# A change to a kernel

A Trainium2 kernel in raw Bass. Each change is traced through the code before it is run; then its result is given, and at the end why.

## The inputs

From the reference program:

~~~python
D_MODEL = 1024
BATCH = 1
SEQ = 1024
DEPTH = 1
DEC_BATCH = 8
DEC_SEQ = 4
PAST_LEN = 8192
PAGE_SIZE = 128
D_CONV = D_MODEL // 2
D_POOL = D_MODEL - D_CONV
D_MIX = D_CONV + D_POOL
CONV_WIDTH = 31
CONV_CTX = CONV_WIDTH - 1
CONV_HEADS = 8
POOL_WINDOWS = (2, 4, 8, 16)
N_POOL_GROUPS = len(POOL_WINDOWS)
POOL_GROUP = D_POOL // N_POOL_GROUPS
POOL_CTX = max(POOL_WINDOWS) - 1
N_MEM = 256
X_HEADS = 4
X_HEAD_DIM = D_MODEL // X_HEADS
D_FF = 4 * D_MODEL
LN_EPS = 1e-5
DN_ALPHA = (2.0 * DEPTH) ** 0.25
DN_BETA = (8.0 * DEPTH) ** -0.25
kernel_name = "hybrid_conv_pool_xattn_decoder_step"
_drawn_inputs = setup_inputs
def setup_inputs(seed: int = 0) -> dict:
    key = jax.random.key(seed)
    ks = iter(jax.random.split(key, 40))
    nrm = lambda shape, scale: jax.random.normal(next(ks), shape, jnp.float32) * scale
    d_in = 2 * D_CONV + D_POOL
    return {
        "x_prompt": nrm((BATCH, SEQ, D_MODEL), 1.0),
        "x_sample": nrm((DEC_BATCH, DEC_SEQ, D_MODEL), 1.0),
        "mem_prompt": nrm((BATCH, N_MEM, D_MODEL), 1.0),
        "cache_mem_k": nrm((DEPTH, DEC_BATCH, N_MEM, X_HEADS, X_HEAD_DIM), 1.0),
        "cache_mem_v": nrm((DEPTH, DEC_BATCH, N_MEM, X_HEADS, X_HEAD_DIM), DN_BETA),
        "state_conv": nrm((DEPTH, DEC_BATCH, CONV_CTX, D_CONV), 0.5),
        "state_pool": nrm((DEPTH, DEC_BATCH, POOL_CTX, D_POOL), 1.0),
        "w_in": nrm((DEPTH, D_MODEL, d_in), D_MODEL ** -0.5),
        "b_in": nrm((DEPTH, d_in), 0.02),
        "conv_w": nrm((DEPTH, CONV_WIDTH, D_CONV), CONV_WIDTH ** -0.5),
        "conv_b": nrm((DEPTH, D_CONV), 0.02),
        "gn_g": 1.0 + nrm((DEPTH, D_CONV), 0.02),
        "gn_b": nrm((DEPTH, D_CONV), 0.02),
        "pool_w": nrm((DEPTH, N_POOL_GROUPS, POOL_GROUP, POOL_GROUP), POOL_GROUP ** -0.5),
        "pool_scale": 1.0 + nrm((DEPTH, D_POOL), 0.1),
        "w_out": nrm((DEPTH, D_MIX, D_MODEL), D_MIX ** -0.5 * DN_BETA),
        "ln1_g": 1.0 + nrm((DEPTH, D_MODEL), 0.02),
        "ln1_b": nrm((DEPTH, D_MODEL), 0.02),
        "xq_w": nrm((DEPTH, D_MODEL, D_MODEL), D_MODEL ** -0.5),
        "xk_w": nrm((DEPTH, D_MODEL, D_MODEL), D_MODEL ** -0.5),
        "xv_w": nrm((DEPTH, D_MODEL, D_MODEL), D_MODEL ** -0.5 * DN_BETA),
        "xo_w": nrm((DEPTH, D_MODEL, D_MODEL), D_MODEL ** -0.5 * DN_BETA),
        "ln2_g": 1.0 + nrm((DEPTH, D_MODEL), 0.02),
        "ln2_b": nrm((DEPTH, D_MODEL), 0.02),
        "w1": nrm((DEPTH, D_MODEL, D_FF), D_MODEL ** -0.5),
        "b1": nrm((DEPTH, D_FF), 0.02),
        "w2": nrm((DEPTH, D_FF, D_MODEL), D_FF ** -0.5 * DN_BETA),
        "b2": nrm((DEPTH, D_MODEL), 0.02),
        "ln3_g": 1.0 + nrm((DEPTH, D_MODEL), 0.02),
        "ln3_b": nrm((DEPTH, D_MODEL), 0.02),
    }
def setup_inputs(seed=0):
    import zlib
    import numpy as np
    out = dict(_drawn_inputs(seed))
    spreads = {}
    factors = {'b_in': 2.689,
     'conv_b': 6.293,
     'gn_g': 21.4,
     'gn_b': 22.128,
     'ln1_g': 2.729,
     'ln1_b': 2.741,
     'ln2_g': 2.706,
     'ln2_b': 2.747,
     'b1': 4.62,
     'b2': 18.826,
     'ln3_g': 7.581,
     'ln3_b': 8.015,
     'pool_scale': 3.84}
    for name, (base, spread) in spreads.items():
        noise = np.random.default_rng([zlib.crc32(name.encode()), seed]).standard_normal(out[name].shape)
        drawn = base * np.exp(spread * noise) if base else spread * noise
        out[name] = __import__('jax').numpy.asarray(drawn.astype(out[name].dtype))
    for name, factor in factors.items():
        out[name] = (out[name] * factor).astype(out[name].dtype)
    return out
~~~

## The kernel

This version passes the check below. Parts that the changes do not touch are left out, as marked.

~~~python
from contextlib import ExitStack
import concourse.bass as bass
from concourse import mybir
P = 128
D = 1024
NB = D // P
TP = 1024
SB, ST = 8, 4
TS = SB * ST
T = TP + TS
D_CONV = 512
CB = D_CONV // P
PB = 4
TAPS = 31
CTX = TAPS - 1
WINDOWS = (2, 4, 8, 16)
PCTX = 15
NMEM = 256
# ... lines 19 to 21 left out
GB = FF // P // FFG
# ... lines 23 to 25 left out
CHUNKS = ((0, 384), (384, 768), (768, 1056))
# ... lines 27 to 29 left out
PIECES += [(slice(k, k + 4), *c) for c in CHUNKS[1:] for k in range(0, NB, 4)]
SLAB = NB * P
EXT = TP + CTX
DEXT = ST + CTX
# ... lines 34 to 40 stand in the diff
COLS = {}
_at = 0
for _name, _n in (("conv_w", CB * TAPS), ("b_in", 12), ("conv_b", 4), ("gn_g", 4), ("gn_b", 4), ("pool_scale", 4),
                  ("ln1_g", 8), ("ln1_b", 8), ("ln2_g", 8), ("ln2_b", 8), ("ln3_g", 8), ("ln3_b", 8),
# ... lines 45 to 50 left out
SIX = {b: 1 for b in range(6)}
LN_MEAN = {6: 2, 7: 1}
def times(n, banks):
    return {b: n * k for b, k in banks.items()}
# ... lines 55 to 62 stand in the diff
          ("T2", SIX, ())]
for _g in range(FFG):
    STAGES += [(f"W1{_g}", *LINEAR), (f"W2{_g}", *LINEAR)]
STAGES += [("C3", LN_MEAN, ()), ("T3", SIX, ())]
FREED, FILLED = {}, {}
_n, _f = {b: 0 for b in range(8)}, {b: 0 for b in range(8)}
for _name, _uses, _silent in STAGES:
    FREED[_name], FILLED[_name] = dict(_n), dict(_f)
# ... lines 71 to 73 left out
def decoder_step(nc, xT, memT, slabs, pool_w, params, consts, conv_state, pool_state, dec_kv,
# ... lines 75 to 78 left out
    AX = mybir.AxisListType.X
# ... lines 80 to 83 left out
    O_Q = O_XL + NB * T * 4
    O_W = O_Q + NB * BLK * 4
    O_KV = O_W + 6 * SLAB * 4
    O_S = O_KV + 32768
    O_PAR = O_S + 4 * T * 4
    O_CON = O_PAR + -(-NPAR // 8) * 32
    O_SMALL = O_CON + NCONST * 4
    def at(name, shape, dt, offset):
        return nc.alloc_sbuf_tensor_at(name, shape, dt, offset=offset)
# ... lines 93 to 96 left out
    qf = at("mix_full", [P, NB, BLK], f32, O_Q)
    mem = at("mem", [P, 2, NB, NMEM], f32r, O_KV + 16384)
    memf = at("mem_full", [P, 2, NB, NMEM], f32, O_KV + 16384)
    raw = at("w_raw", [P, 2, SLAB], f32, O_W)
    raw_slots = [raw[:, b, :].rearrange("p (a n) -> p a n", a=2) for b in range(2)]
    wh = at("w_high", [P, 2, SLAB], f32r, O_W + 2 * SLAB * 4)
    wl = at("w_low", [P, 2, SLAB], f32r, O_W + 4 * SLAB * 4)
    kh = at("k_high", [P, NB, NMEM], f32r, O_KV)
    kl = at("k_low", [P, NB, NMEM], f32r, O_KV + 8192)
# ... lines 106 to 112 stand in the diff
    pth = at("prob_t_high", [P, 2, 4, 2 * P], f32r, O_S + 8192)
    ptl = at("prob_t_low", [P, 2, 4, 2 * P], f32r, O_XH)
    qz = at("dec_q", [P, NB, SB, HEADS * ST], f32, O_XH + 2 * T * 4)
    dkv = at("dec_kv", [P, RING, D], f32, O_XH + 3 * T * 4)
# ... lines 117 to 123 stand in the diff
    par = at("params", [P, NPAR], f32, O_PAR)
    con = at("consts", [P, NCONST], f32, O_CON)
    small = at("small", [P, 80], f32, O_SMALL)
    ones = at("ones", [P, 1], f32, O_SMALL + 320)
    poolw = qf[:, CB - 1, BLK - PB * P:BLK]
    inv128, inv64, ident = con[:, 0:P], con[:, P:2 * P], con[:, 2 * P:3 * P]
    def col(name, i=0, n=1):
        c = COLS[name] + i
        return par[:, c:c + n] if isinstance(c, int) else par[:, bass.ds(c, n)]
    ps = [ctx.enter_context(nc.psum_tensor(f"bank{b}", [P, 512], f32)) for b in range(6)]
    conv_sum = ctx.enter_context(nc.psum_tensor("conv_sum", [P, TP], f32))
    ps += [conv_sum[:, b * 512:(b + 1) * 512] for b in range(2)]
    sems = {}
    def sem(name):
        if name not in sems:
            sems[name] = ctx.enter_context(nc.semaphore(name))
        return sems[name]
    full = [sem(f"bank_full{b}") for b in range(8)]
    free = [sem(f"bank_free{b}") for b in range(8)]
    split_done, used = sem("split_done"), sem("slab_used")
    class Own:
        def __init__(self, eng, name):
            self.eng, self.sem, self.n = eng, sem(name), 0
        def done(self, ins):
            ins.then_inc(self.sem, 1)
            self.n += 1
            return self.n
        def wait(self, n=None):
            self.eng.wait_ge(self.sem, self.n if n is None else n)
        def link(self, ins):
            self.done(ins)
            self.wait()
    def conv_dec(i):
        return qf[:, i, EXT:EXT + SB * DEXT].rearrange("p (b n) -> p b n", b=SB)
    def pool_dec(g):
        return qf[:, CB + g, PEXT:PEXT + SB * DPEXT].rearrange("p (b n) -> p b n", b=SB)
    def by_request(ap):
        return ap.rearrange("p (b n) -> p b n", b=SB)
    def over_blocks(ap, n=NB):
        return ap.unsqueeze(1).broadcast_to([P, n, ap.shape[-1]])
    def slab_arrived(eng, stage, n, p, c, i, last=2):
        b = 3 * p + c
        if c == last:
            eng.wait_ge(used, n + 1)
        else:
            eng.wait_ge(full[b], FILLED[stage][b] + i + 1)
        return b
    def halves(w, p):
        return w[:, p, :].rearrange("p (a n) -> p a n", a=2)
# ... lines 173 to 175 left out
    def _(sp):
        def load(n, p):
            sp.dma_start(raw[:, p, :], slabs[bass.ds(n, 1)].rearrange("a p n -> p (a n)")).then_inc(sem(f"raw_in{p}"), 16)
# ... lines 179 to 197 left out
        def loads(lo, hi):
            with sp.Fori(lo // 2, hi // 2) as i:
                for p in range(2):
                    sp.wait_ge(split_done, 2 * i + p - 1)
                    load(2 * i + p, p)
        loads(2, S_K)
        for n in range(S_K, S_E1):
            k = (n - S_K) % 4
            if n < S_K + 2:
                sp.wait_ge(split_done, n - 1)
# ... lines 208 to 214 stand in the diff
                sp.wait_ge(sem("dec_used"), n - RING + 1)
            sp.dma_start(dkv[:, n % RING, :], dec_kv[n]).then_inc(sem(f"dec_in{n % RING}"), 16)
        loads(S_XO + 4, NSLAB)
        for c, (a, z) in enumerate(CHUNKS):
            for h in range(2):
                sp.wait_ge(sem("x_norm"), NB * (6 + c) + 4 * (h + 1))
                f = slice(4 * h, 4 * h + 4)
                sp.dma_start(yT[:, f, a:z], xf[:, f, a:z]).then_inc(sem("y_out"), 16)
        sp.wait_ge(sem("y_out"), 96)
        sp.wait_ge(sem("k_out"), 16)
        sp.wait_ge(sem("v_out"), 16)
        for i in range(CB):
            sp.wait_ge(sem(f"conv_out{i}"), 32)
        for g in range(PB):
            sp.wait_ge(sem(f"pool_out{g}"), 32)
# ... lines 230 to 235 stand in the diff
        def split(n, p, turn, own=0):
            pool.wait_ge(sem(f"raw_in{p}"), 16 * (turn + 1 - own // 4))
            if not (isinstance(n, int) and n < 2):
# ... lines 239 to 245 stand in the diff
                for p in range(2):
                    split(2 * i + p, p, i, MEM_SLABS if lo >= S_E1 else 0)
        def restore(b):
            pool.tensor_tensor(xf[:, b, :], xh[:, b, :].bitcast(f32), xl[:, b, :].bitcast(f32), ALU.add)\
                .then_inc(sem("x_restored"), 1)
        def square_sum(n, *blocks):
            scr = s3 if n == 3 else s
# ... lines 253 to 281 stand in the diff
            restore(b)
        split(31, 1, 15, MEM_SLABS)
        splits(32, 34)
        split(34, 0, 17, MEM_SLABS)
        pool.wait_ge(sem("gn_n"), CB)
        pool.memset(inv64, 1.0 / D).then_inc(sem("inv_d_set"), 1)
# ... lines 288 to 300 left out
        pool.wait_ge(used, S_XQ + 8)
# ... lines 302 to 334 left out
    def _(pe):
        def take(b, n):
            if not (isinstance(n, int) and n == 0):
                pe.wait_ge(free[b], n)
# ... lines 339 to 342 left out
        def slab_chunk(stage, p, c, i, parts, a, z, ready, signal):
            b = 3 * p + c
            take(b, FREED[stage][b] + i)
            for k in range(NB):
# ... lines 347 to 349 left out
                high, low = parts(k, a, z)
                last = product(ps[b][:, 0:z - a], wh[:, p, w], wl[:, p, w], high, low, k == 0, k == NB - 1)
            last.then_inc(signal, 1)
        def slab(stage, n, p, i, parts, chunks=CHUNKS, ready=None, after=None):
# ... lines 354 to 358 left out
        def pair_by_chunks(stage, n0, ready):
            for c, (a, z) in enumerate(CHUNKS):
                for p in range(2):
                    if c == 0:
                        pe.wait_ge(split_done, n0 + p + 1)
# ... lines 364 to 368 left out
        def x_parts(k, a, z):
# ... lines 370 to 372 left out
        def pairs(stage, n0, lo, hi, parts, chunks=CHUNKS, ready=None):
            with pe.Fori(lo, hi) as i:
                for p in range(2):
                    slab(stage, n0 + 2 * i + p, p, i, parts, chunks, ready)
        def first_pair(stage, n0, parts, chunks=CHUNKS, ready=None):
            for p in range(2):
                slab(stage, n0 + p, p, 0, parts, chunks, ready if p == 0 else None)
        def x_ready(c, k):
# ... lines 381 to 389 stand in the diff
                pe.wait_ge(sem("split_half"), 2 * i + p + 1)
                take(3 * p, FREED["K"][3 * p] + i)
                for k in range(NB):
                    if k == 4:
                        pe.wait_ge(split_done, S_K + 2 * i + p + 1)
# ... lines 395 to 406 stand in the diff
                if z > TP:
                    last = pe.matmul(ps[b][:, zp - a:z - a], w, pool_dec(g)[:, :, PCTX:DPEXT], start=True, stop=True)
                last.then_inc(full[b], 1)
        for i in range(4):
            for p in range(2):
                pe.wait_ge(sem("split_half"), S_V - S_K + 2 * i + p + 1)
                for mt in range(2):
# ... lines 414 to 419 stand in the diff
                        if mt == 0 and k == 2:
                            pe.wait_ge(split_done, S_V + 2 * i + p + 1)
                        w = slice(k * 256, (k + 1) * 256)
                        last = product(ps[b][:, o:o + 256], mem[:, 0, 4 * p + k, m], mem[:, 1, 4 * p + k, m],
                                       wh[:, p, w], wl[:, p, w], p == 0 and k == 0, p == 1 and k == 3)
                    if mt == 1:
# ... lines 426 to 438 stand in the diff
                    if after and m == 1:
                        after(c)
        def gn_means(i):
            for c, (a, z) in enumerate(CHUNKS):
# ... lines 443 to 445 left out
                pe.matmul(ps[b][:, 0:z - a], inv64, qf[:, i, a:z], start=True, stop=True).then_inc(full[b], 1)
        def gn_variances(i):
# ... lines 448 to 455 left out
            if i == CB - 1:
                last.then_inc(full[6], 1)
        def gn_spread(i):
            for c, (a, z) in enumerate(CHUNKS):
                u = 3 * i + c
                b = 6 + u % 2
# ... lines 462 to 469 stand in the diff
            gn_means(i)
        half_slab("E1", S_E1 + 2, 0, 2, CB)
        for i in range(CB):
            gn_variances(i)
        half_slab("E1", S_E1 + 3, 1, 3, CB, blocks=(0,))
        pe.wait_ge(sem("gn_select"), 1)
# ... lines 476 to 479 left out
        def ln_pivot(n):
            pe.wait_ge(sem("ln_y"), n)
            for c, (a, z) in enumerate(CHUNKS):
                b = 6 + c % 2
                take(b, FREED[f"C{n}"][b] + c // 2)
                pe.matmul(ps[b][:, 0:z - a], inv128, xf[:, 0, a:z], start=True, stop=True).then_inc(full[b], 1)
        def ln_stats(n, c):
            a, z = CHUNKS[c]
            src = s3 if n == 3 else s
            pe.wait_ge(sem("inv_d_set"), 1)
            pe.wait_ge(sem("ln_d7"), 3 * (n - 1) + c + 1)
            take(c, FREED[f"T{n}"][c])
            pe.matmul(ps[c][:, 0:z - a], inv64, src[:, 0, a:z], start=True, stop=False)
            pe.matmul(ps[c][:, 0:z - a], inv64, xf[:, NB - 1, a:z], start=False, stop=True).then_inc(full[c], 1)
            pe.wait_ge(sem("ln_sq7"), 3 * (n - 1) + c + 1)
# ... lines 495 to 502 stand in the diff
        half_slab("E2", S_E2 + 3, 1, 3, 0, after=lambda c: ln_stats(1, c - 1) if c else None)
        ln_stats(1, 2)
        def x_normed(n):
            def ready(c, k):
# ... lines 507 to 510 left out
        def scores(t):
            for h in range(HEADS):
# ... lines 513 to 516 left out
                for k in range(2):
                    f = 2 * h + k
                    tok = slice(t * P, (t + 1) * P)
# ... lines 520 to 546 left out
        pe.wait_ge(sem("kv_low"), 2)
# ... lines 548 to 641 left out
    def _(act):
        own = Own(act, "act_own")
        for i, (f, a, z) in enumerate(PIECES):
            act.wait_ge(sem(f"x_in{i}"), 16)
            act.copy(xh[:, f, a:z], xf[:, f, a:z]).then_inc(sem("x_high"), 1)
# ... lines 647 to 669 stand in the diff
                if z > TP:
                    own.done(ins)
                    ins = act.activation(pool_dec(g)[:, :, PCTX:DPEXT], by_request(ps[b][:, zp - a:z - a]),
                                         ACT.Identity, bias=col("b_in", 2 * CB + g))
# ... lines 674 to 682 stand in the diff
        def slab_high(n):
            p, k, turn = n % 2, (n - S_K) % 4, (n - S_K) // 4
            before = S_K // 2 if k < 2 else 0
            act.wait_ge(sem(f"raw_in{k}"), 16 * (before + turn + 1))
# ... lines 687 to 722 stand in the diff
        for i in range(CB):
            act.wait_ge(sem("gn_d"), 3 * (i + 1))
            act.activation(qf[:, i, T:2 * T], qf[:, i, 0:T], ACT.Square).then_inc(sem("gn_sq"), 1)
        act.wait_ge(full[6], FILLED["GV"][6] + 1)
        act.activation(s[0:GROWS, 0, 0:CHUNKS[0][1]], ps[6][0:GROWS, 0:CHUNKS[0][1]], ACT.Sqrt, bias=par[0:GROWS, COLS["eps"]:COLS["eps"] + 1])\
            .then_inc(free[6], 1)
        for i in range(CB):
            act.wait_ge(sem("gn_n"), i + 1)
            act.activation(qf[:, i, T:2 * T], qf[:, i, 0:T], ACT.Silu, scale=col("gn_g", i), bias=col("gn_b", i))\
                .then_inc(sem("gn_out"), 1)
            act.wait_ge(sem("gn_out"), i + 1)
            act.copy(q[:, i, 0, :], qf[:, i, T:2 * T]).then_inc(sem("mix_high"), 1)
        def ln(n, scr):
# ... lines 736 to 741 stand in the diff
                if j >= 2:
                    act.wait_ge(sem("ln_sq_used"), (NB - 2) * (n - 1) + j - 1)
                act.activation(scr[:, 3 if j else 1, :], xf[:, j, :], ACT.Square).then_inc(sem("ln_sq"), 1)
            act.wait_ge(sem("ln_sq_used"), (NB - 2) * n)
# ... lines 746 to 749 left out
            def mean_square(c):
                a, z = CHUNKS[c]
                act.wait_ge(full[c], FILLED[f"T{n}"][c] + 1)
                act.activation(scr[:, 0, a:z], ps[c][:, 0:z - a], ACT.Square).then_inc(sem("ln_mean_sq"), 1)
                if n == 3:
                    act.wait_ge(full[3 + c], FILLED["T3"][3 + c] + 1)
                    act.copy(scr[:, 1, a:z], ps[c][:, 0:z - a]).then_inc(sem("ln_mean_kept"), 1)
            def std(c):
                a, z = CHUNKS[c]
                act.wait_ge(sem("ln_var"), 3 * (n - 1) + c + 1)
                act.activation(scr[:, 2, a:z], scr[:, 2, a:z], ACT.Sqrt, bias=col("eps")).then_inc(sem("ln_std"), 1)
            def affine(c, half):
                a, z = CHUNKS[c]
                for j in range(4 * half, 4 * half + 5):
                    if j < 4 * half + 4:
# ... lines 765 to 768 left out
                        act.activation(xf[:, j, a:z], xf[:, j, a:z], ACT.Identity, scale=col(f"ln{n}_g", j),
                                       bias=col(f"ln{n}_b", j)).then_inc(sem("x_norm"), 1)
# ... lines 771 to 791 left out
        def prob_exp(t):
            for h in range(HEADS):
# ... lines 794 to 799 left out
                ins = act.activation(prob[:, t % 2, h * NMEM:(h + 1) * NMEM], ps[b][:, (h % 2) * NMEM:(h % 2 + 1) * NMEM],
# ... lines 801 to 864 left out
        for g in range(FFG):
            stage, n0 = f"W1{g}", S_FF + g * 2 * GB
            for i in range(GB // 2):
                for p in range(2):
                    j = 2 * i + p
                    for c, (a, z) in enumerate(CHUNKS):
                        done = 24 * g + 3 * j + c
# ... lines 872 to 880 left out
    def _(dve):
        own = Own(dve, "dve_own")
        stt, tt, ts = dve.scalar_tensor_tensor, dve.tensor_tensor, dve.tensor_scalar
        for i, (f, a, z) in enumerate(PIECES):
            dve.wait_ge(sem("x_high"), i + 1)
            tt(xl[:, f, a:z], xf[:, f, a:z], xh[:, f, a:z].bitcast(f32), ALU.subtract).then_inc(sem("x_low"), 1)
        dve.wait_ge(sem("mem_high"), 1)
        tt(mem[:, 1], memf[:, 1], mem[:, 0].bitcast(f32), ALU.subtract).then_inc(sem("mem_low"), 1)
        dve.wait_ge(sem("const_in"), 32)
        dve.wait_ge(sem("pad_done"), 2)
        def tap(i, k):
            u, w = qf[:, i, k:k + TP], col("conv_w", TAPS * i + k)
            if k == 0:
                dve.wait_ge(sem("u_done"), 2 * (i + 1))
                return ts(conv_sum[:], u, w, col("conv_b", i), ALU.mult, ALU.add)
            out = qf[:, i, 0:TP] if k == TAPS - 1 else conv_sum[:]
            return stt(out, u, w, conv_sum[:], ALU.mult, ALU.add)
# ... lines 898 to 910 stand in the diff
            if hi == TAPS:
# ... lines 912 to 953 stand in the diff
            for c, (a, z) in enumerate(CHUNKS):
                b = 3 * m + c
                if b == 5:
                    dve.wait_ge(used, S_E1 + turn + 1)
                else:
                    dve.wait_ge(full[b], FILLED["E1"][b] + turn + 1)
# ... lines 960 to 967 stand in the diff
                b = 6 + u % 2
                dve.wait_ge(full[b], FILLED["GM"][b] + u // 2 + 1)
# ... lines 970 to 981 stand in the diff
        e1_join(5)
        dve.wait_ge(free[6], FREED["GV"][6] + 1)
        dve.reciprocal(s[0:GROWS, 0, 0:CHUNKS[0][1]], s[0:GROWS, 0, 0:CHUNKS[0][1]]).then_inc(sem("gn_rstd"), 1)
        e1_join(6)
        for i in range(CB):
            for c, (a, z) in enumerate(CHUNKS):
                u = 3 * i + c
                b = 6 + u % 2
                dve.wait_ge(full[b], FILLED["GT"][b] + u // 2 + 1)
                tt(qf[:, i, a:z], qf[:, i, a:z], ps[b][:, 0:z - a], ALU.mult).then_inc(free[b], 1)
            for u in (3 * i + 1, 3 * i + 2):
                dve.wait_ge(free[6 + u % 2], FREED["GT"][6 + u % 2] + u // 2 + 1)
            dve.sem_inc(sem("gn_n"), 1)
        for i in range(CB):
            dve.wait_ge(sem("mix_high"), 3 * PB + i + 1)
            tt(q[:, i, 1, :], qf[:, i, T:2 * T], q[:, i, 0, :].bitcast(f32), ALU.subtract).then_inc(sem("mix_low"), 1)
        e1_join(7)
        dve.wait_ge(sem("k_out"), 16)
        tt(kl[:], kf[:], kh[:].bitcast(f32), ALU.subtract).then_inc(sem("kv_low"), 1)
# ... lines 1001 to 1003 left out
        tt(vl[:], vf[:], vh[:].bitcast(f32), ALU.subtract).then_inc(sem("kv_low"), 1)
# ... lines 1005 to 1015 left out
        def ln_last(n, scr, join):
# ... lines 1017 to 1031 left out
            def centre(c, h):
# ... lines 1033 to 1035 left out
                ins = tt(x4, x4, over_blocks(ps[c][:, 0:z - a], 4), ALU.subtract)
# ... lines 1037 to 1116 left out
        def normalise(t):
            for j in range(2):
# ... lines 1119 to 1121 left out
                for h in (2 * j, 2 * j + 1):
                    head = prob[:, t % 2, h * NMEM:(h + 1) * NMEM]
# ... lines 1124 to 1134 left out
        def o_low(i, hh):
            for j in range(2):
                b = 6 + j
                dve.wait_ge(sem("o_high"), 2 * (2 * i + hh) + j + 1)
                f, tok = 4 * hh + 2 * j, slice(2 * P * i, 2 * P * (i + 1))
# ... lines 1140 to 1183 left out
        for g in range(FFG):
            n0 = S_FF + g * 2 * GB
            for j in range(GB):
                p = j % 2
                for c, (a, z) in enumerate(CHUNKS):
                    done = 24 * g + 3 * j + c
# ... lines 1190 to 1209 left out
def kernel(x_prompt, x_sample, mem_prompt, cache_mem_k, cache_mem_v, state_conv, state_pool,
# ... lines 1211 to 1219 left out
    def blocks(w, k=NB):
        w = np.asarray(w)
        return w.reshape(k, P, -1, P).transpose(2, 1, 0, 3).reshape(-1, P, k * P)
    def paired(w):
# ... lines 1224 to 1237 stand in the diff
        cols.append(np.asarray(v[0]).reshape(-1, P).T)
    ramp = np.array([[1.0 / min(t + 1, w) for t in range(16)] for w in WINDOWS], np.float32).reshape(1, -1)
    fixed = [np.repeat(ramp, P, 0), np.full((P, 1), EPS, np.float32),
             np.pad(np.repeat(np.eye(2, dtype=np.float32) / 64, 64, 0), ((0, 0), (GROWS - 2, GROWS - 2)))]
# ... lines 1242 to 1261 left out
    for name, shape in outs.items():
# ... lines 1263 to 1274 left out
~~~

## The check

Each version is built for the chip and then run in the instruction-level simulator with its race detector on. The run must end, and the outputs must be finite and agree with the reference within bounds. A version can fail by a data race, a semaphore race, a deadlock, NaN or inf, wrong values, a read of memory that it has not written, or a refusal by the build. The simulator fills memory that was never written with NaN and refuses most reads of bytes that still belong to an earlier tile.

## Change 1, to the kernel above

~~~diff
--- before.py
+++ after.py
@@ -34,7 +34,9 @@
 PEXT = TP + PCTX
 DPEXT = ST + PCTX
 BLK = 2 * T
-S_A, S_P, S_K, S_V, S_E1, S_E2, S_XQ, S_XO, S_FF = 0, 8, 12, 20, 28, 32, 36, 44, 52
+S_IN, S_K, S_V, S_E1, S_E2, S_XQ, S_XO, S_FF = 0, 12, 20, 28, 32, 36, 44, 52
+VALUE, GATE, POOLED = (0, 2, 6, 10), (1, 3, 7, 11), (9, 8, 5, 4)
+POOL_BANKS = (2, 5, 0, 3)
 MEM_SLABS = S_E1 - S_K
 NSLAB = S_FF + FFG * 2 * GB
 GROWS = 3 * 2 * CB
@@ -55,8 +57,8 @@
 LINEAR = (times(4, SIX), (2, 5))
 ONE_BANK = ({0: 4, 3: 4}, (0, 3))
 HALVES = (times(4, SIX), (5,))
-STAGES = [("A", *LINEAR), ("P", times(2, SIX), (2, 5)), ("K", *ONE_BANK), ("PM", times(2, SIX), ()),
-          ("V", {0: 1, 1: 1, 3: 1, 4: 1}, (3, 4)), ("E1", *HALVES), ("GM", {6: 6, 7: 6}, ()), ("GV", {6: 1}, ()), ("GT", {6: 6, 7: 6}, ()),
+STAGES = [("IN", times(6, SIX), (2, 5)), ("K", *ONE_BANK), ("V", {0: 1, 1: 1, 3: 1, 4: 1}, (3, 4)),
+          ("PM", {b: 3 for b in POOL_BANKS}, ()), ("E1", *HALVES), ("GM", {6: 6, 7: 6}, ()), ("GV", {6: 1}, ()), ("GT", {6: 6, 7: 6}, ()),
           ("E2", *HALVES), ("C1", LN_MEAN, ()), ("T1", SIX, ()),
           ("XQ", *LINEAR), ("ATT", {0: 4, 1: 4, 2: 4, 3: 4, 4: 8, 5: 8, 6: 8, 7: 8}, ()),
           ("DEC", {0: 6, 1: 6, 2: 3, 3: 2, 4: 4, 5: 4, 6: 4, 7: 4}, tuple(range(8))), ("XO", *LINEAR), ("C2", LN_MEAN, ()),
@@ -106,7 +108,7 @@
     kf = at("k_full", [P, NB, NMEM], f32, O_KV + 8192)
     vh = at("v_high", [P, 2, D], f32r, O_KV + 16384)
     vl = at("v_low", [P, 2, D], f32r, O_KV + 24576)
-    vf = at("v_full", [P, 2, D], f32, O_KV + 24576)
+    vf = at("v_full", [P, 2, D], f32, O_S + 2 * T * 4)
     s = at("scratch", [P, 4, T], f32, O_S)
     raw_slots += [s[:, b, 0:SLAB].rearrange("p (a n) -> p a n", a=2) for b in range(2)]
     prob = at("prob", [P, 2, HEADS * NMEM], f32, O_S)
@@ -117,7 +119,8 @@
     dprob = at("dec_prob", [HEADS * ST, SB, NMEM], f32, O_S)
     dpt = at("dec_prob_t", [P, SB, 2, HEADS * ST], f32, O_S + 8192)
     dout = at("dec_out", [P, 2, D], f32, O_XH)
-    gsel = at("gn_select", [GROWS, GROWS, P // 2], f32, O_S + 2 * T * 4)
+    gsel = at("gn_select", [GROWS, GROWS, P // 2], f32, O_S + 2048)
+    sums = at("window_sums", [P, 2, T], f32, O_KV)
     acc = at("ffn_sum", [P, NB, T], f32, O_KV)
     relu = at("relu", [P, 2, T], f32, O_KV + NB * T * 4)
     s3 = at("ln3_scratch", [P, 4, T], f32, O_XH)
@@ -208,7 +211,10 @@
             elif n >= S_K + 4:
                 sp.wait_ge(split_done, n - 3)
             sp.dma_start(raw_slots[k], slabs[n].rearrange("p (a n) -> p a n", a=2)).then_inc(sem(f"raw_in{k}"), 16)
-        loads(S_E1, S_XO + 4)
+        for p in range(2):
+            sp.wait_ge(split_done, S_E1 - 3 + p)
+            load(S_E1 + p, p)
+        loads(S_E1 + 2, S_XO + 4)
         sp.wait_ge(sem("x_restored"), 2 * NB)
         for n in range(4 * SB):
             if n >= RING:
@@ -230,6 +236,7 @@
     @block.gpsimd
     def _(pool):
         high_done = sem("high_done")
+        own = Own(pool, "pool_own")
         one = ones[:].broadcast_to([P, SLAB])
         pool.memset(ones[:], 1.0).then_inc(sem("one_set"), 1)
         pool.wait_ge(sem("one_set"), 1)
@@ -239,7 +246,7 @@
                 pool.wait_ge(used, n - 1)
                 pool.sem_inc(sem("slot_turned"), 1)
             pool.tensor_tensor(wh[:, p, :], raw[:, p, :], one, ALU.mult).then_inc(high_done, 1)
-            pool.wait_ge(high_done, n + 1 - own)
+            pool.wait_ge(high_done, n + 1 - (S_E1 - 2 if own else 0))
             pool.tensor_tensor(wl[:, p, :], raw[:, p, :], wh[:, p, :].bitcast(f32), ALU.subtract).then_inc(split_done, 1)
         def splits(lo, hi):
             with pool.Fori(lo // 2, hi // 2) as i:
@@ -253,29 +260,97 @@
             for j in blocks:
                 pool.wait_ge(sem("ln_sq"), (NB - 1) * (n - 1) + j + 1)
                 pool.tensor_tensor(scr[:, 1, :], scr[:, 1, :], scr[:, 3, :], ALU.add).then_inc(sem("ln_sq_used"), 1)
+        def low(n):
+            p = n % 2
+            pool.wait_ge(sem("in_w_high"), n - 1)
+            pool.tensor_tensor(wl[:, p, :], raw[:, p, :], wh[:, p, :].bitcast(f32), ALU.subtract).then_inc(split_done, 1)
+        def mem_low(k, turn):
+            p = k % 2
+            for a in range(2):
+                pool.wait_ge(sem("mem_w_high"), 8 * turn + 2 * k + a + 1)
+                pool.sem_inc(sem("slot_turned"), 1)
+                pool.tensor_tensor(halves(wl, p)[:, a], raw_slots[k][:, a], halves(wh, p)[:, a].bitcast(f32), ALU.subtract)\
+                    .then_inc(split_done if a else sem("split_half"), 1)
+        def gated(i):
+            for c in range(3):
+                pool.wait_ge(free[3 + c], FREED["IN"][3 + c] + GATE[i] // 2 + 1)
+            pool.tensor_tensor(qf[:, i, CTX:EXT], s[:, 3, 0:TP], s[:, 2, 0:TP], ALU.mult).then_inc(sem("u_done"), 1)
+            pool.tensor_tensor(conv_dec(i)[:, :, CTX:DEXT], by_request(s[:, 3, TP:T]), by_request(s[:, 2, TP:T]),
+                               ALU.mult).then_inc(sem("u_done"), 1)
+        def level(g, w):
+            if w == 1:
+                return qf[:, CB + g, 0:PEXT], pool_dec(g)
+            j = (w.bit_length() - 1) % 2
+            n, nd, o = PEXT - (w - 1), DPEXT - (w - 1), 1200 + 160 * j
+            return sums[:, j, 0:n], qf[:, CB + g, o:o + SB * nd].rearrange("p (b n) -> p b n", b=SB)
+        def widen(g, w):
+            if w == 1:
+                pool.wait_ge(sem("pool_out%d" % g), 32)
+            (cur, cdec), (nxt, ndec) = level(g, w), level(g, 2 * w)
+            n, nd = nxt.shape[-1], ndec.shape[-1]
+            own.done(pool.tensor_tensor(nxt, cur[:, w:w + n], cur[:, 0:n], ALU.add))
+            own.link(pool.tensor_tensor(ndec, cdec[:, :, w:w + nd], cdec[:, :, 0:nd], ALU.add))
+        def window_mean(g):
+            wn = WINDOWS[g]
+            (cur, cdec), sdec = level(g, wn), pool_dec(g)
+            tok = qf[:, CB + g, PCTX:PEXT]
+            lead = PCTX - (wn - 1)
+            head = small[:, 64:80]
+            own.link(pool.tensor_tensor(head, cur[:, lead:lead + 16], col("ramp", 16 * g, 16), ALU.mult))
+            own.link(pool.tensor_tensor(head, head, tok[:, 0:16], ALU.subtract))
+            mean, mdec, now = cur[:, lead:lead + TP], cdec[:, :, lead:lead + ST], sdec[:, :, PCTX:DPEXT]
+            own.done(pool.tensor_scalar(mean, mean, 1.0 / wn, None, ALU.mult))
+            own.link(pool.tensor_scalar(mdec, mdec, 1.0 / wn, None, ALU.mult))
+            own.done(pool.tensor_tensor(now, mdec, now, ALU.subtract))
+            own.link(pool.tensor_tensor(tok, mean, tok, ALU.subtract))
+            own.link(pool.tensor_copy(tok[:, 0:16], head))
+            pool.sem_inc(sem("delta_done"), 1)
         split(0, 0, 0)
         split(1, 1, 0)
         pool.memset(qf[:, 0:CB, 0:CTX], 0.0).then_inc(sem("pad_done"), 1)
         pool.memset(qf[:, CB:NB, 0:PCTX], 0.0).then_inc(sem("pad_done"), 1)
-        for i in range(CB):
-            split(2 + 2 * i, 0, 1 + i)
-            for b in range(6):
-                pool.wait_ge(free[b], FREED["A"][b] + i + 1)
-            pool.tensor_tensor(qf[:, i, CTX:EXT], s[:, 3, 0:TP], s[:, 2, 0:TP], ALU.mult).then_inc(sem("u_done"), 1)
-            pool.tensor_tensor(conv_dec(i)[:, :, CTX:DEXT], by_request(s[:, 3, TP:T]), by_request(s[:, 2, TP:T]),
-                               ALU.mult).then_inc(sem("u_done"), 1)
-            split(3 + 2 * i, 1, 1 + i)
-        splits(10, 12)
-        with pool.Fori(0, MEM_SLABS // 4) as i:
+        pool.wait_ge(sem("const_in"), 32)
+        low(2)
+        gated(0)
+        low(3)
+        low(4)
+        low(5)
+        gated(1)
+        low(6)
+        widen(3, 1)
+        widen(3, 2)
+        widen(3, 4)
+        low(7)
+        widen(3, 8)
+        window_mean(3)
+        low(8)
+        widen(2, 1)
+        widen(2, 2)
+        low(9)
+        gated(2)
+        widen(2, 4)
+        low(10)
+        window_mean(2)
+        low(11)
+        widen(1, 1)
+        widen(1, 2)
+        window_mean(1)
+        mem_low(0, 0)
+        widen(0, 1)
+        window_mean(0)
+        mem_low(1, 0)
+        mem_low(2, 0)
+        gated(3)
+        mem_low(3, 0)
+        with pool.Fori(1, MEM_SLABS // 4 - 1) as i:
             for k in range(4):
-                p = k % 2
-                for a in range(2):
-                    pool.wait_ge(sem("mem_w_high"), 8 * i + 2 * k + a + 1)
-                    pool.sem_inc(sem("slot_turned"), 1)
-                    pool.tensor_tensor(halves(wl, p)[:, a], raw_slots[k][:, a], halves(wh, p)[:, a].bitcast(f32), ALU.subtract)\
-                        .then_inc(split_done if a else sem("split_half"), 1)
+                mem_low(k, i)
+        for k in range(4):
+            mem_low(k, MEM_SLABS // 4 - 1)
+            if k:
+                restore(k - 1)
         splits(28, 30)
-        for b in range(4):
+        for b in range(3, NB):
             restore(b)
         split(30, 0, 15, MEM_SLABS)
         for b in range(4, NB):
@@ -381,9 +456,8 @@
             for i, (f, a, _) in enumerate(PIECES):
                 if (k, CHUNKS[c][0]) == (f.start, a):
                     pe.wait_ge(sem("x_low"), i + 1)
-        first_pair("A", S_A, x_parts, ready=x_ready)
-        pairs("A", S_A, 1, 4, x_parts)
-        pairs("P", S_P, 0, 2, x_parts)
+        first_pair("IN", S_IN, x_parts, ready=x_ready)
+        pairs("IN", S_IN, 1, 6, x_parts)
         pe.wait_ge(sem("mem_low"), 1)
         with pe.Fori(0, 4) as i:
             for p in range(2):
@@ -395,12 +469,14 @@
                     w = slice(k * P, (k + 1) * P)
                     last = product(ps[3 * p][:, 0:NMEM], wh[:, p, w], wl[:, p, w], mem[:, 0, k], mem[:, 1, k], k == 0, k == 7)
                 last.then_inc(used, 1)
-        pe.wait_ge(sem("pool_w_in"), 16)
-        for g in range(PB):
-            pe.wait_ge(sem("delta_done"), 2 * (g + 1))
-            for c, (a, z) in enumerate(CHUNKS):
-                b = 3 * (g % 2) + c
-                take(b, FREED["PM"][b] + g // 2)
+        def pool_map(g):
+            if g == 0:
+                pe.wait_ge(sem("pool_w_in"), 16)
+                pe.wait_ge(sem("delta_done"), PB)
+            for c, (a, z) in enumerate(CHUNKS):
+                turn, b = divmod(3 * g + c, 4)
+                b = POOL_BANKS[b]
+                take(b, FREED["PM"][b] + turn)
                 w = poolw[:, g * P:(g + 1) * P]
                 zp = min(z, TP)
                 last = pe.matmul(ps[b][:, 0:zp - a], w, qf[:, CB + g, PCTX + a:PCTX + zp], start=True, stop=True)
@@ -414,6 +490,8 @@
                     b = 3 * mt + i // 2
                     if p == 0 and i % 2 == 0:
                         take(b, FREED["V"][b])
+                    if mt == 1 and i >= 2:
+                        pool_map(2 * (i - 2) + p)
                     m = slice(mt * P, (mt + 1) * P)
                     o = (i % 2) * 256
                     for k in range(4):
@@ -426,13 +504,15 @@
                         last.then_inc(used, 1)
                     elif p == 1 and i % 2 == 1:
                         last.then_inc(full[b], 1)
-        def half_slab(stage, n, p, turn, k0, after=None, blocks=(0, 1)):
+        def half_slab(stage, n, p, turn, k0, after=None, blocks=(0, 1), ready=None):
             pe.wait_ge(split_done, n + 1)
             for m in blocks:
                 for c, (a, z) in enumerate(CHUNKS):
                     b = 3 * m + c
                     take(b, FREED[stage][b] + turn)
                     for k in range(4):
+                        if ready and m == 0 and c == 0:
+                            pe.wait_ge(sem("mix_low"), ready + k)
                         w = slice((m * 4 + k) * P, (m * 4 + k + 1) * P)
                         last = product(ps[b][:, 0:z - a], wh[:, p, w], wl[:, p, w], *q_parts(k0 + k, a, z), k == 0, k == 3)
                     last.then_inc(used if b == 5 else full[b], 1)
@@ -462,8 +542,7 @@
                 take(b, FREED["GT"][b] + u // 2)
                 row = 2 * (CB * c + i)
                 pe.matmul(ps[b][:, 0:z - a], gsel[:, row:row + 2, :], s[0:GROWS, 0, 0:z - a], start=True, stop=True).then_inc(full[b], 1)
-        pe.wait_ge(sem("mix_low"), PB)
-        half_slab("E1", S_E1, 0, 0, CB)
+        half_slab("E1", S_E1, 0, 0, CB, ready=1)
         half_slab("E1", S_E1 + 1, 1, 1, CB)
         pe.wait_ge(sem("conv_kept"), CB)
         for i in range(CB):
@@ -495,8 +574,7 @@
             take(3 + c, FREED[f"T{n}"][3 + c])
             pe.matmul(ps[3 + c][:, 0:z - a], inv64, src[:, 1, a:z], start=True, stop=False)
             pe.matmul(ps[3 + c][:, 0:z - a], inv64, src[:, 3, a:z], start=False, stop=True).then_inc(full[3 + c], 1)
-        pe.wait_ge(sem("mix_low"), PB + CB)
-        half_slab("E2", S_E2, 0, 0, 0)
+        half_slab("E2", S_E2, 0, 0, 0, ready=PB + 1)
         ln_pivot(1)
         half_slab("E2", S_E2 + 1, 1, 1, 0)
         half_slab("E2", S_E2 + 2, 0, 2, 0)
@@ -647,23 +725,32 @@
         act.wait_ge(sem("mem_in"), 16)
         act.copy(mem[:, 0], memf[:, 1]).then_inc(sem("mem_high"), 1)
         act.wait_ge(sem("const_in"), 32)
-        for i in range(CB):
+        def in_high(n):
+            p = n % 2
+            act.wait_ge(sem(f"raw_in{p}"), 16 * (n // 2 + 1))
+            act.wait_ge(used, n - 1)
+            act.copy(wh[:, p, :], raw[:, p, :]).then_inc(sem("in_w_high"), 1)
+        def gate_part(i, n, j, func, bias):
+            p = n % 2
+            for c, (a, z) in enumerate(CHUNKS):
+                b = slab_arrived(act, "IN", n, p, c, n // 2)
+                act.activation(s[:, j, a:z], ps[b][:, 0:z - a], func, bias=col("b_in", bias)).then_inc(free[b], 1)
+        def value(i):
             if i >= 1:
                 act.wait_ge(sem("u_done"), 2 * i)
-            for c, (a, z) in enumerate(CHUNKS):
-                b = slab_arrived(act, "A", S_A + 2 * i, 0, c, i)
-                act.activation(s[:, 3, a:z], ps[b][:, 0:z - a], ACT.Identity, bias=col("b_in", i)).then_inc(free[b], 1)
-            for c, (a, z) in enumerate(CHUNKS):
-                b = slab_arrived(act, "A", S_A + 2 * i + 1, 1, c, i)
-                act.activation(s[:, 2, a:z], ps[b][:, 0:z - a], ACT.Sigmoid, bias=col("b_in", CB + i)).then_inc(free[b], 1)
+            gate_part(i, VALUE[i], 3, ACT.Identity, i)
+        def gate(i):
+            gate_part(i, GATE[i], 2, ACT.Sigmoid, CB + i)
+        def conv_outputs(i):
             act.wait_ge(sem("u_done"), 2 * (i + 1))
             act.dma_start(conv_p[:, i], qf[:, i, EXT - CTX:EXT]).then_inc(sem(f"conv_out{i}"), 16)
             act.wait_ge(sem("conv_state_in"), 16 * CB)
             act.dma_start(conv_s[:, i], conv_dec(i)[:, :, ST:DEXT]).then_inc(sem(f"conv_out{i}"), 16)
         def pool_inputs(g):
-            p, turn = g % 2, g // 2
-            for c, (a, z) in enumerate(CHUNKS):
-                b = slab_arrived(act, "P", S_P + g, p, c, turn)
+            n = POOLED[g]
+            p, turn = n % 2, n // 2
+            for c, (a, z) in enumerate(CHUNKS):
+                b = slab_arrived(act, "IN", n, p, c, turn)
                 zp = min(z, TP)
                 ins = act.activation(qf[:, CB + g, PCTX + a:PCTX + zp], ps[b][:, 0:zp - a], ACT.Identity,
                                      bias=col("b_in", 2 * CB + g))
@@ -674,9 +761,12 @@
                 ins.then_inc(free[b], 1)
                 if z > TP:
                     own.wait()
-                    act.wait_ge(free[b], FREED["P"][b] + turn + 1)
-            act.wait_ge(free[3 * p], FREED["P"][3 * p] + turn + 1)
-            act.wait_ge(free[3 * p + 1], FREED["P"][3 * p + 1] + turn + 1)
+                    act.wait_ge(free[b], FREED["IN"][b] + turn + 1)
+        def pool_outputs(g):
+            n = POOLED[g]
+            p, turn = n % 2, n // 2
+            act.wait_ge(free[3 * p], FREED["IN"][3 * p] + turn + 1)
+            act.wait_ge(free[3 * p + 1], FREED["IN"][3 * p + 1] + turn + 1)
             act.wait_ge(sem("pool_state_in"), 16 * PB)
             act.dma_start(pool_p[:, g], qf[:, CB + g, PEXT - PCTX:PEXT]).then_inc(sem(f"pool_out{g}"), 16)
             act.dma_start(pool_s[:, g], pool_dec(g)[:, :, ST:DPEXT]).then_inc(sem(f"pool_out{g}"), 16)
@@ -687,36 +777,82 @@
             act.wait_ge(used, n - 1)
             for a in range(2):
                 act.copy(halves(wh, p)[:, a], raw_slots[k][:, a]).then_inc(sem("mem_w_high"), 1)
-        for g in range(PB - 1):
-            pool_inputs(g)
+        value(0)
+        in_high(2)
+        gate(0)
+        in_high(3)
+        conv_outputs(0)
+        value(1)
+        in_high(4)
+        gate(1)
+        in_high(5)
+        conv_outputs(1)
+        pool_inputs(3)
+        in_high(6)
+        pool_outputs(3)
+        pool_inputs(2)
+        in_high(7)
+        pool_outputs(2)
+        value(2)
+        in_high(8)
+        gate(2)
+        in_high(9)
+        conv_outputs(2)
+        pool_inputs(1)
+        in_high(10)
+        pool_outputs(1)
+        pool_inputs(0)
+        in_high(11)
+        pool_outputs(0)
+        value(3)
         slab_high(S_K)
-        pool_inputs(PB - 1)
+        gate(3)
         slab_high(S_K + 1)
+        act.wait_ge(sem("delta_done"), PB)
         for j in range(NB):
             slab_high(S_K + 2 + j)
             b = slab_arrived(act, "K", S_K + j, j % 2, 0, j // 2, last=0)
             act.copy(kf[:, j, :], ps[b][:, 0:NMEM]).then_inc(sem("k_full"), 1)
             act.copy(kh[:, j, :], ps[b][:, 0:NMEM]).then_inc(free[b], 1)
+            if j == 3:
+                conv_outputs(3)
         act.wait_ge(sem("k_full"), NB)
         act.dma_start(kT, kf[:]).then_inc(sem("k_out"), 16)
-        for g in range(PB):
-            banks = [3 * (g % 2) + c for c in range(3)]
-            act.wait_ge(full[banks[2]], FILLED["PM"][banks[2]] + g // 2 + 1)
-            for c, (a, z) in enumerate(CHUNKS):
-                b = banks[c]
-                act.wait_ge(full[b], FILLED["PM"][b] + g // 2 + 1)
+        def pool_high(g):
+            turn, b = divmod(3 * g + 2, 4)
+            b = POOL_BANKS[b]
+            act.wait_ge(full[b], FILLED["PM"][b] + turn + 1)
+            for c, (a, z) in enumerate(CHUNKS):
+                turn, b = divmod(3 * g + c, 4)
+                b = POOL_BANKS[b]
+                act.wait_ge(full[b], FILLED["PM"][b] + turn + 1)
                 act.activation(q[:, CB + g, 0, a:z], ps[b][:, 0:z - a], ACT.Copy, scale=col("pool_scale", g))\
                     .then_inc(sem("mix_high"), 1)
-        for n in range(S_V + 2, S_E1):
+        def v_part(i):
+            act.wait_ge(used, S_V + 4 * (i + 1))
+            act.wait_ge(full[i], FILLED["V"][i] + 1)
+            w = slice(i * 512, (i + 1) * 512)
+            for mt in range(2):
+                b = 3 * mt + i
+                ins = act.copy(vf[:, mt, w], ps[b][:])
+                if i == 0:
+                    ins.then_inc(free[b], 1)
+                else:
+                    ins.then_inc(sem("v_full"), 1)
+                    act.copy(vh[:, mt, w], ps[b][:]).then_inc(free[b], 1)
+        for n in range(S_V + 2, S_V + 6):
             slab_high(n)
-        act.wait_ge(used, S_E1)
-        for b in (0, 1, 3, 4):
-            mt, i = divmod(b, 3)
-            if mt == 0:
-                act.wait_ge(full[b], FILLED["V"][b] + 1)
-            w = slice(i * 512, (i + 1) * 512)
-            act.copy(vf[:, mt, w], ps[b][:]).then_inc(sem("v_full"), 1)
-            act.copy(vh[:, mt, w], ps[b][:]).then_inc(free[b], 1)
+        v_part(0)
+        pool_high(0)
+        slab_high(S_V + 6)
+        pool_high(1)
+        slab_high(S_V + 7)
+        pool_high(2)
+        pool_high(3)
+        v_part(1)
+        act.wait_ge(free[3], FREED["V"][3] + 1)
+        for mt in range(2):
+            act.copy(vh[:, mt, 0:512], vf[:, mt, 0:512]).then_inc(sem("v_full"), 1)
         act.wait_ge(sem("v_full"), 4)
         act.dma_start(v_out, vf[:]).then_inc(sem("v_out"), 16)
         act.copy(gsel[:], ident[0:GROWS, 0:GROWS].unsqueeze(2).broadcast_to([GROWS, GROWS, P // 2])).then_inc(sem("gn_select"), 1)
@@ -736,6 +872,8 @@
             for c, (a, z) in enumerate(CHUNKS):
                 b = 6 + c % 2
                 act.wait_ge(full[b], FILLED[f"C{n}"][b] + c // 2 + 1)
+                if n == 1 and c == 0:
+                    act.wait_ge(sem("kv_low"), 2)
                 act.copy(scr[:, 2, a:z], ps[b][:, 0:z - a]).then_inc(free[b], 1)
             for j in range(NB - 1):
                 act.wait_ge(sem("ln_d"), (NB - 1) * (n - 1) + j + 1)
@@ -898,13 +1036,16 @@
         def sample_conv(i):
             dve.wait_ge(sem("conv_state_in"), 16 * CB)
             w = col("conv_w", TAPS * i, TAPS).unsqueeze(1).broadcast_to([P, SB, TAPS])
-            tmp = qf[:, i, EXT + SB * DEXT:EXT + SB * DEXT + SB * TAPS].rearrange("p (b n) -> p b n", b=SB)
-            dst = by_request(s[:, i % 2, TP:T])
+            n = SB * TAPS
             for t in range(ST):
-                own.link(tt(tmp, conv_dec(i)[:, :, t:t + TAPS], w, ALU.mult))
-                own.link(dve.tensor_reduce(dst[:, :, t:t + 1], tmp, AX, ALU.add))
+                tmp = conv_sum[:, t * n:(t + 1) * n].rearrange("p (b n) -> p b n", b=SB)
+                own.done(tt(tmp, conv_dec(i)[:, :, t:t + TAPS], w, ALU.mult))
+            own.wait()
+            dst = small[:, 32 * (i % 2):32 * (i % 2) + TS]
+            own.link(dve.tensor_reduce(dst, conv_sum[:, 0:ST * n].rearrange("p (m n) -> p m n", n=TAPS), AX, ALU.add))
             dve.wait_ge(sem(f"conv_out{i}"), 32)
-            ts(qf[:, i, TP:T], s[:, i % 2, TP:T], col("conv_b", i), None, ALU.add).then_inc(sem("conv_kept"), 1)
+            ts(by_request(qf[:, i, TP:T]), dst.rearrange("p (t b) -> p b t", t=ST), col("conv_b", i), None, ALU.add)\
+                .then_inc(sem("conv_kept"), 1)
         def conv(i, lo=0, hi=TAPS):
             for k in range(lo, hi):
                 own.link(tap(i, k))
@@ -912,42 +1053,15 @@
                 sample_conv(i)
         def mix_low(g):
             for c, (a, z) in enumerate(CHUNKS):
-                b = 3 * (g % 2) + c
+                b = POOL_BANKS[(3 * g + c) % 4]
                 dve.wait_ge(sem("mix_high"), 3 * g + c + 1)
                 stt(q[:, CB + g, 1, a:z], ps[b][:, 0:z - a], col("pool_scale", g), q[:, CB + g, 0, a:z].bitcast(f32),
                     ALU.mult, ALU.subtract).then_inc(free[b], 1)
             for c in range(3):
-                b = 3 * (g % 2) + c
-                dve.wait_ge(free[b], FREED["PM"][b] + g // 2 + 1)
+                turn, b = divmod(3 * g + c, 4)
+                b = POOL_BANKS[b]
+                dve.wait_ge(free[b], FREED["PM"][b] + turn + 1)
             dve.sem_inc(sem("mix_low"), 1)
-        def window(g):
-            dve.wait_ge(sem("pool_out%d" % g), 32)
-            src, sdec = qf[:, CB + g, 0:PEXT], pool_dec(g)
-            n, nd, w = PEXT, DPEXT, 1
-            cur, cdec = src, sdec
-            base = CB + g
-            while w < WINDOWS[g]:
-                j = 2 + (w.bit_length() - 1) % 2
-                n, nd = n - w, nd - w
-                nxt = s[:, j, 0:n]
-                o = 1200 + 160 * (j - 2)
-                ndec = qf[:, base, o:o + SB * nd].rearrange("p (b n) -> p b n", b=SB)
-                tt(nxt, cur[:, w:w + n], cur[:, 0:n], ALU.add).then_inc(own.sem, 1)
-                tt(ndec, cdec[:, :, w:w + nd], cdec[:, :, 0:nd], ALU.add).then_inc(own.sem, 1)
-                own.n += 2
-                own.wait()
-                cur, cdec, w = nxt, ndec, 2 * w
-            wn = WINDOWS[g]
-            tok = qf[:, base, PCTX:PEXT]
-            lead = PCTX - (wn - 1)
-            head = small[:, 64:80]
-            own.link(tt(head, cur[:, lead:lead + 16], col("ramp", 16 * g, 16), ALU.mult))
-            own.link(tt(head, head, tok[:, 0:16], ALU.subtract))
-            own.link(stt(tok, cur[:, lead:lead + TP], 1.0 / wn, tok, ALU.mult, ALU.subtract))
-            own.link(dve.tensor_copy(tok[:, 0:16], head))
-            dve.sem_inc(sem("delta_done"), 1)
-            stt(sdec[:, :, PCTX:DPEXT], cdec[:, :, lead:lead + ST], 1.0 / wn, sdec[:, :, PCTX:DPEXT],
-                ALU.mult, ALU.subtract).then_inc(sem("delta_done"), 1)
         def e1_join(j):
             dve.wait_ge(sem("x_restored"), j + 1)
             m, turn = j % 2, j // 2
@@ -960,8 +1074,6 @@
                 stt(xf[:, j, a:z], xf[:, j, a:z], ALPHA, ps[b][:, 0:z - a], ALU.mult, ALU.add).then_inc(free[b], 1)
         for i in range(CB - 1):
             conv(i)
-        for g in range(PB):
-            window(g)
         def gn_centre(i):
             for c, (a, z) in enumerate(CHUNKS):
                 u = 3 * i + c
@@ -970,12 +1082,21 @@
                 tt(qf[:, i, a:z], qf[:, i, a:z], ps[b][:, 0:z - a], ALU.subtract).then_inc(free[b], 1)
                 dve.wait_ge(free[b], FREED["GM"][b] + u // 2 + 1)
                 dve.sem_inc(sem("gn_d"), 1)
-        conv(CB - 1, 0, 8)
-        for g in range(PB):
-            mix_low(g)
-        conv(CB - 1, 8)
-        for j in range(4):
-            e1_join(j)
+        conv(CB - 1, 0, 14)
+        mix_low(0)
+        conv(CB - 1, 14, 17)
+        mix_low(1)
+        conv(CB - 1, 17, 20)
+        mix_low(2)
+        conv(CB - 1, 20, 22)
+        mix_low(3)
+        conv(CB - 1, 22, 25)
+        e1_join(0)
+        conv(CB - 1, 25, 29)
+        e1_join(1)
+        conv(CB - 1, 29)
+        e1_join(2)
+        e1_join(3)
         for i in range(CB):
             gn_centre(i)
         e1_join(4)
@@ -1224,14 +1345,16 @@
         return blocks(w, 4).reshape(4, 2, P, 4 * P).transpose(0, 2, 1, 3).reshape(4, P, SLAB)
     x = np.concatenate([np.asarray(x_prompt).reshape(TP, D), np.asarray(x_sample).reshape(TS, D)])
     win = blocks(w_in[0])
-    order = [n for i in range(CB) for n in (i, CB + i)]
+    order = [0] * 12
+    for i in range(4):
+        order[VALUE[i]], order[GATE[i]], order[POOLED[i]] = i, CB + i, 2 * CB + i
     ff = []
     up, down = blocks(w1[0]), np.asarray(w2[0]).reshape(FFG, D, D)
     for g in range(FFG):
         ff += [up[g * GB:(g + 1) * GB], blocks(down[g])]
     wo = np.asarray(w_out[0])
     wv = np.asarray(xv_w[0]).reshape(2, 4, P, 4, 256).transpose(3, 0, 2, 1, 4).reshape(NB, P, SLAB)
-    slabs = np.concatenate([win[order], win[8:12], blocks(xk_w[0]), wv,
+    slabs = np.concatenate([win[order], blocks(xk_w[0]), wv,
                             paired(wo[D_CONV:]), paired(wo[:D_CONV]), blocks(xq_w[0]), blocks(xo_w[0])] + ff)
     cols = [np.asarray(conv_w[0]).reshape(TAPS, CB, P).transpose(2, 1, 0).reshape(P, -1)]
     for v in (b_in, conv_b, gn_g, gn_b, pool_scale, ln1_g, ln1_b, ln2_g, ln2_b, ln3_g, ln3_b, b1, b2):
~~~

### Trace

1. Hunks in order.
 - Constants: stages A and P become IN (12 slabs), with tables `VALUE`, `GATE`, `POOLED`, `POOL_BANKS`.
 - `STAGES`: IN uses each of banks 0-5 six times; PM comes after V on banks 2, 5, 0, 3, three uses each.
 - Buffers: `vf` moves to scratch rows 2-3, `gsel` to `O_S + 2048`, and `sums` is new at `O_KV`.
 - SP: slabs 28 and 29 load earlier.
 - Pool: `own`, a new high_done offset, `low`, `mem_low`, `gated`, `widen`, `window_mean`, a new order, and new restore loops.
 - PE: IN pairs, `pool_map` inside V, and `ready` in `half_slab`.
 - ACT: `in_high`, new gate order, `pool_high`, `v_part`, and a kv_low wait in `ln`.
 - DVE: `sample_conv` through `conv_sum`, `mix_low` banks, windows removed, and conv 3 interleaved with joins.
 - Host: slab order.

2. Slab order. VALUE (0,2,6,10), GATE (1,3,7,11) and POOLED (9,8,5,4) cover 0..11 once each. `order` puts i, 4+i and 8+g at those places. ACT consumes 0,1,2,3,4,5,6,7,8,9,10,11 in rising order: value0, gate0, value1, gate1, pool3, pool2, value2, gate2, pool1, pool0, value3, gate3. All values are even (banks 0-2) and all gates odd (banks 3-5), which matches `free[3 + c]` in `gated`.

3. Weight halves. `in_high(2)` waits raw_in0 at 32 and used 1, then raises in_w_high to 1; `low(2)` waits n - 1 = 1. For n = 11 the wait is 10, the tenth copy. The old `wl` content is protected by ACT's `used` wait, which precedes that copy. SP's reload of slab n waits split_done n - 1, raised by `low(n-2)` after ACT's copy.

4. high_done now counts only splits 0 and 1 before slab 28. For n = 28 the wait is 29 - 26 = 3, the third increment. raw_in0 is awaited at 16*(15-4) = 176: six IN loads, four memory loads, then slab 28, eleven in all. SP loads slab 28 after split_done 25, when slab 24 has left raw slot 0. The counts agree.

5. Scratch. `vf` covers floats 2112..4160, rows 2-3. Is gated(3) finished with them? `conv_outputs(3)` waits u_done 8 before `v_part(0)`. `gsel` covers floats 512..2048: clear of `vf` and of the 384 floats of standard deviation. It does lie on raw slots 2 and 3, but `v_part(1)` waits used 28, after slab 27.

6. `vh` lies on `mem[:, 0]`. `v_part(0)` writes only `vf`; `vh` is written after used 28. v_full gets two increments from `v_part(1)` and two from the final copies, reaching 4.

7. Windows. `sums` is 8448 bytes at `O_KV`, over kh and 256 bytes of kf. ACT waits delta_done 4 before its first kf write. Decode sums start at 1200 and 1360, with the first ending at 1200 + 8*17 = 1336 (w=4) and the other at 1360 + 144 = 1504; pool_dec ends at 1191. Widths: nd + w equals the previous width each time. Every dependent pair has `own.link`.

8. PM banks. Map g, chunk c has index 3g+c: 0..11 over four banks, three turns each. PE's V bank 0 is taken before PM bank 0, and ACT frees it in `v_part(0)` before `pool_high(0)`. ACT waits for the last chunk of g before overwriting block CB+g. PE's needs on DVE frees go through `mix_low`, spread between taps of conv 3, so no cycle appears.

9. `sample_conv`: four products of 248 floats fill 992 of 1024 in `conv_sum`, after the last tap was linked. The reduction gives 32 values in (t, b) order, and `"p (t b) -> p b t"` restores request order. conv_out is awaited before columns 1024..1056 are written.

10. Restore loops. New code: three calls `restore(k - 1)` for k = 1, 2, 3 give blocks 0, 1, 2. After `splits(28, 30)`, `for b in range(3, NB): restore(b)` gives 3, 4, 5, 6, 7. Then `split(30, 0, 15, MEM_SLABS)`, and the context line `for b in range(4, NB):` still stands, with its body `restore(b)` as the first printed line after the hunk. Does that loop really survive? The hunk ends at that `for`, and no other hunk touches its body. Blocks 4..7 are therefore restored twice, and x_restored reaches 3 + 5 + 4 = 12 where the earlier code gave 8.

11. Who touches `xf[:, 4]` meanwhile? `e1_join(4)` waits x_restored 5, which the first pass already meets. It also waits for E1 turn 2, slab 30, whose PE pass needs split_done 31. That is raised by `split(30)`, issued on Pool before the second loop. Nothing makes DVE wait for the second `restore(4)`. DVE reads and writes `xf[:, 4, a:z]` while Pool may write the same bytes: unordered. `e1_join(5)` has the same shape: its x_restored 6 is already met and it too uses slab 30. Joins 6 and 7 use slab 31, whose split follows the second loop, so they are ordered.

12. Does another wait order them? DVE passes gn_centre first, fed by PE's `gn_means`. PE waits conv_kept and bank frees there, and neither is a signal from Pool after split 30. Pool's gn_n wait comes after the restores. The gap stays open.

13. Values. `restore` computes xh + xl into xf. The lines placing xf, xh and xl are left out. If xl shares xf's bytes, as kl shares kf's, a second pass yields xh + x, nearly twice x, in blocks 4..7. If not, the sum is repeated harmlessly unless it erases a join. The later wait `x_restored` at `2 * NB` = 16 is also met four restores early, since 12 are already counted; SP could then overwrite xh scratch with `dkv` while Pool still reads it.

14. Weighing. The weights, banks and windows close. The duplicated restore of blocks 4..7 is present on every schedule and leaves the Pool write unordered with `e1_join(4)` and `e1_join(5)`. A race detector meets that before outputs are compared; wrong values are the second candidate. Forecast: a data race on `xf` between Pool and DVE.

Verdict before the run: it fails with a data race (chance of passing: 4 in 100).

### Result

The version read memory that it had not written, or went out of bounds.

~~~text
RuntimeError: Attempt to read data for sbuf tensor x_low_50 (id: 7) accessed memory that's potentially conflicting with
  - x_full_51 (line 94, 
~~~

## Trying a fix

Steps 10 and 13 found it, as a possibility in 13: the message, cut after `line 94,`, puts `x_low_50` and `x_full_51` on conflicting bytes. The second `restore` of blocks 4 to 7 reads `xl` where the first wrote `xf`. `range(3, NB)` set it off; each block needs one restore.

~~~diff
--- before.py
+++ after.py
@@ -351,5 +351,5 @@
                 restore(k - 1)
         splits(28, 30)
-        for b in range(3, NB):
+        for b in range(3, 4):
             restore(b)
         split(30, 0, 15, MEM_SLABS)
~~~

Blocks 0 and 1 are restored between memory slabs, block 2 after the last of them, block 3 after slabs 28 and 29, blocks 4 to 7 after `split(30)`. Each is restored once, so `x_restored` stands at 8 and `2 * NB` regains its meaning. `e1_join(4)` and `e1_join(5)` again wait for their own restore. No deadlock appears, since split 30 needs no later join. The remaining risk is a fault in the large change's scratch, bank or left-out lines that the first stop hid. Chance of passing: 88 in 100.

The patched version passed the check.

The pass confirms that the repeated restores brought on the refused read. The patched version was not run on a chip. The patch cures the fault: it removes duplicate work and adds no wait. The early restores of blocks 0 to 2 in the loop over the last memory slabs stay. What it gives up is restoring blocks 4 to 7 before `split(30, 0, 15, MEM_SLABS)`. Deleting the second loop instead would also leave one restore per block, but that was not run.

## Why change 1 failed

The deciding rule comes from the stated check: bytes last written under one tensor may, for most reads, not be read under another that lies on them. Before the change, `for b in range(4):` and `for b in range(4, NB):` split the blocks without overlap.

A chip would be harmed too (not run): if the blocks coincide, as is likely, the second pass stores xh + (xh + xl), nearly twice x, and the early count lets DVE's join run beside that write.

The trace in hindsight. Step 10 found the doubled `restore(b)` correctly, and step 13 asked the right question: "If xl shares xf's bytes". It then left the sharing open and considered only wrong values, never the refused read of a replaced tensor. Step 14 chose the race with the joins over the refused read, which, given the sharing, comes at the second pass itself, before either join has run.

The printed code pointed to the sharing. `O_Q = O_XL + NB * T * 4` leaves room for one x-sized array, and a `restore` from the two halves suggests that forming `xl` destroyed `xf`. `kl` and `kf` both stand at `O_KV + 8192`.

Step 7 misadded: at w = 4 the decode width is 19 - 3 = 16, so that buffer ends at 1200 + 128 = 1328; nothing depends on it. The race in step 11 and the early `2 * NB` wait in step 13 both come from the second pass; the patched version has neither. `x_restored` 5 is then raised by the one `restore(4)` that comes before the joins, and the count stands at 8 after that `restore(7)`. That the wait for `2 * NB` is then right rests on the later restores, whose lines are left out.

To carry over. When calls that each block needs once are moved between loops, list every block index over all the loops, unchanged context loops included. Where the step rebuilds a tensor over its own source, a repeated index is a read of replaced data.
